# A change to a kernel

A Trainium2 kernel in Tile for eight cores. Each change is traced through the code before it is run; then its result is given, and at the end why.

## The inputs

From the reference program:

~~~python
D_MODEL = 1024
BATCH = 1
SEQ = 1024
DEPTH = 1
D_A = 512
D_B = 512
N_HEADS = 8
HEAD_DIM = 64
D_C = N_HEADS * HEAD_DIM
CONV_WIDTH = 31
CHUNK = 128
N_GROUPS_B = 4
GROUP_DIM_B = D_B // N_GROUPS_B
Q_BLOCK = 128
N_BRANCHES = 3
EPS = 1e-6
SPLIT_SIZES = (N_BRANCHES * D_MODEL, 2 * D_A, D_A, 2 * D_B, D_B, D_C, D_C, D_C, D_C, N_HEADS)
N_IN = N_BRANCHES * D_MODEL + 3 * D_A + 3 * D_B + 4 * D_C + N_HEADS
kernel_name = "hybrid_gated_conformer_gmlp_fox"
_first_inputs = setup_float32
_narrow_inputs = setup_float32
~~~

The reference program's inputs, by name, type and shape, before any split over the cores:

~~~text
x: bfloat16 [1, 1024, 1024]
norm_g: bfloat16 [1, 1024]
w_in: bfloat16 [1, 1024, 8200]
b_gate: bfloat16 [1, 3072]
conv_w: bfloat16 [1, 31, 512]
conv_b: bfloat16 [1, 512]
conv_norm_g: bfloat16 [1, 512]
conv_norm_b: bfloat16 [1, 512]
w_a: bfloat16 [1, 512, 1024]
gmlp_norm_g: bfloat16 [1, 512]
w_s: bfloat16 [1, 4, 128, 128]
b_s: bfloat16 [1, 4, 128]
w_b: bfloat16 [1, 512, 1024]
q_norm_g: bfloat16 [1, 64]
k_norm_g: bfloat16 [1, 64]
b_f: bfloat16 [1, 8]
w_c: bfloat16 [1, 512, 1024]
w_out: bfloat16 [1, 1024, 1024]
~~~

## The kernel

This version passes the check below.

~~~python
import numpy as np
import ml_dtypes
import concourse.bass as bass
import concourse.tile as tile
from concourse import mybir
from concourse.libnrt import (
    PhysicalAddress,
    get_dma_mask_from_physical,
    logical_to_physical_core_id,
)
BF = mybir.dt.bfloat16
F32 = mybir.dt.float32
I32 = mybir.dt.int32
ALU = mybir.AluOpType
ACTF = mybir.ActivationFunctionType
AX = mybir.AxisListType
EPS = 1e-6
NEG = -1e30
ALL = ("core_a", "core_b", "hbm")
GROUPS = [list(range(8))]
LNEXP = "natural_log_exp_and_others"
EXPTANH = "exp_and_others"
_W = dict(I4=32, J0=36, J1=36, J2=36, J3=36, MS=128, MT=128, TRI=128, BLK=128, IND=4, UP=64, D4=4, D12=4)
_OFF = {}
_o = 0
for _n, _w in _W.items():
    _OFF[_n] = _o
    _o += _w
C_END = _o
C_SPLIT = _OFF["MS"]
def input_shard_spec():
    return {
        "x": (None, ALL, None),
        "conv_w": (None, None, ALL),
        "conv_b": (None, ALL),
        "conv_norm_g": (None, ALL),
        "conv_norm_b": (None, ALL),
        "gmlp_norm_g": (None, ALL),
        "w_a": (None, None, ALL),
        "w_b": (None, None, ALL),
        "w_c": (None, None, ALL),
        "w_s": (None, ("core_a", "core_b"), None, None),
        "b_s": (None, ("core_a", "core_b"), None),
        "b_f": (None, ALL),
    }
def _constants():
    c = np.zeros((128, C_END), np.float32)
    p = np.arange(128)[:, None]
    f = np.arange(128)[None, :]
    def put(n, a):
        c[:, _OFF[n]:_OFF[n] + _W[n]] = a
    put("MS", np.where(f > p, NEG, 0.0))
    put("MT", np.where(f < p, NEG, 0.0))
    put("TRI", p <= f)
    put("BLK", (p // 64 == f // 64) / 64.0)
    put("I4", (p % 32) == np.arange(32)[None, :])
    sh = np.arange(36)[None, :] // 4
    po = np.arange(36)[None, :] % 4
    for pi in range(4):
        put("J%d" % pi, 0.5 * (p == 30 - 4 * sh + pi - po) * (p <= 30))
    put("IND", (p // 32) == np.arange(4)[None, :])
    put("D4", (p < 4) * (p == np.arange(4)[None, :]))
    put("D12", (p < 12) * (p // 3 == np.arange(4)[None, :]))
    a = np.arange(8)
    put("UP", np.broadcast_to((a[None, :] < a[:, None]).reshape(1, 64), (128, 64)))
    return c.astype(ml_dtypes.bfloat16)
class _InOrder:
    def __init__(self, tc, eng):
        self._tc, self._eng, self._last = tc, eng, None
    def chain(self, ins):
        if self._last is not None:
            self._tc.add_manual_dep(
                ins, self._last.name,
                mybir.DependencyInfo(mybir.DependencyClass.NoSync, mybir.DependencyReason.SCHED_ONLY),
                reason="engine order")
        self._last = ins
    def __getattr__(self, name):
        fn = getattr(self._eng, name)
        def call(*a, **k):
            r = fn(*a, **k)
            self.chain(r.ins)
            return r
        return call
def _sync(tc, later, earlier, why):
    tc.add_manual_dep(
        later.ins, earlier.ins.name,
        mybir.DependencyInfo(mybir.DependencyClass.Sync, mybir.DependencyReason.DATA),
        reason=why,
    )
def kernel(tc, ins, outs):
    with tc.sbuf_pool(name="sb", bufs=1) as sb, tc.psum_pool(name="pw", bufs=4) as pw, \
            tc.psum_pool(name="pn", bufs=4) as pn:
        _body(tc, ins, outs, sb, pw, pn)
def _body(tc, ins, outs, sb, pw, pn):
    nc = tc.nc
    V, S, G, T, SP = (_InOrder(tc, e) for e in (nc.vector, nc.scalar, nc.gpsimd, nc.tensor, nc.sync))
    out = outs[0]
    w_in = ins["w_in"][0]
    def st(name, shape, dt=BF):
        return sb.tile(shape, dt, name=name, tag=name)
    def psw():
        return pw.tile([128, 512], F32, name="psw", tag="psw")
    def psn():
        return pn.tile([128, 512], F32, name="psn", tag="psn")
    mm = T.matmul
    def rsqrt_cols(E, name, dst, v):
        n = v.shape[1]
        y = st(name + "_y", [128, n], F32)
        a = st(name + "_a", [128, n], F32)
        hv = st(name + "_h", [128, n], F32)
        E.tensor_scalar(out=y[:].bitcast(I32), in0=v.bitcast(I32), scalar1=-0.5, scalar2=float(0x5F3759DF),
                        op0=ALU.mult, op1=ALU.add)
        E.tensor_scalar(out=hv[:], in0=v, scalar1=-0.5, scalar2=None, op0=ALU.mult)
        for i in range(2):
            E.tensor_tensor(out=a[:], in0=y[:], in1=y[:], op=ALU.mult)
            E.tensor_tensor(out=a[:], in0=a[:], in1=hv[:], op=ALU.mult)
            E.tensor_scalar(out=a[:], in0=a[:], scalar1=1.5, scalar2=None, op0=ALU.add)
            E.tensor_tensor(out=dst if i == 1 else y[:], in0=a[:], in1=y[:], op=ALU.mult)
    xs = st("xs", [128, 1024])
    S.dma_start(out=xs[:], in_=ins["x"][0])
    pid = nc.sync.partition_id()
    idt = st("idt", [128, 128])
    S.dma_start(out=idt[:], in_=nc.inline_tensor(np.eye(128).astype(ml_dtypes.bfloat16), name="ident")[:, :])
    ident = idt[:]
    ngr = st("ngr", [8, 128])
    S.dma_start(out=ngr[:], in_=ins["norm_g"][0].rearrange("(k p) -> k p", p=128))
    S.preload_act_table_set(LNEXP)
    def wload(dst, off, n):
        return SP.dma_start(
            out=dst, in_=w_in[:, bass.ds(off + pid * n, n)].rearrange("(k p) c -> p k c", p=128))
    def sec(s):
        return 3072 + 512 * s
    U_, G_, ZA, UB, VB, ZB, Q_, K_, VV, CZ = range(10)
    w_qk = st("w_qk", [128, 8, 128])
    w_vv = st("w_vv", [128, 8, 129])
    w_ug = st("w_ug", [128, 8, 128])
    w_zz = st("w_zz", [128, 8, 128])
    w_uc = st("w_uc", [128, 8, 128])
    w_g = st("w_g", [128, 8, 3, 128])
    wload(w_ug[:, :, 0:64], sec(U_), 64)
    wload(w_ug[:, :, 64:128], sec(G_), 64)
    wload(w_vv[:, :, 0:64], sec(VB), 64)
    wload(w_vv[:, :, 64:128], sec(VV), 64)
    SP.dma_start(out=w_vv[:, :, 128:129], in_=w_in[:, bass.ds(8192 + pid, 1)].rearrange("(k p) c -> p k c", p=128))
    cst = st("cst", [128, C_END])
    consts = nc.inline_tensor(_constants(), name="consts")
    def C(n, rows=slice(0, 128)):
        return cst[rows, _OFF[n]:_OFF[n] + _W[n]]
    par = st("par", [128, 12])
    for i, n in enumerate(("conv_b", "conv_norm_g", "conv_norm_b")):
        if i == 2:
            SP.dma_start(out=cst[:, 0:C_SPLIT], in_=consts[:, 0:C_SPLIT])
            cw = st("cw", [31, 64])
            SP.dma_start(out=cw[:], in_=ins["conv_w"][0])
            wsr = st("wsr", [128, 128])
            SP.dma_start(out=wsr[:], in_=ins["w_s"][0, 0])
        for g in range(2):
            SP.dma_start(out=par[:, 2 * i + g:2 * i + g + 1], in_=ins[n][0:1, 32 * g:32 * g + 32].to_broadcast([4, 32]))
    SP.dma_start(out=par[:, 6:7], in_=ins["gmlp_norm_g"][0:1, :].to_broadcast([2, 64]))
    SP.dma_start(out=par[0:64, 7:8], in_=ins["q_norm_g"][0].rearrange("(c u) -> c u", u=1))
    SP.dma_start(out=par[64:128, 7:8], in_=ins["k_norm_g"][0].rearrange("(c u) -> c u", u=1))
    SP.dma_start(out=par[:, 8:9], in_=ins["b_f"][0:1, :].to_broadcast([128, 1]))
    SP.dma_start(out=par[:, 9:12], in_=ins["b_gate"][0].rearrange("(g c p) -> g c p", g=3, p=128)[
        :, bass.ds(pid, 1), :].rearrange("g c p -> p (g c)"))
    SP.dma_start(out=cst[:, C_SPLIT:], in_=consts[:, C_SPLIT:])
    bsb = st("bsb", [128, 128])
    SP.dma_start(out=bsb[:], in_=ins["b_s"][0].to_broadcast([128, 128]))
    hT = st("hT", [128, 8, 1024])
    vall = st("vall", [128, 8, 8], F32)
    call = st("call", [128, 8, 16], F32)
    exA = [st("exA%d" % c, [128, 8, 256]) for c in range(2)]
    exB = [st("exB%d" % c, [128, 8, 256]) for c in range(2)]
    exC = [st("exC%d" % c, [128, 8, 256]) for c in range(2)]
    mr = [st("mr%d" % i, [128, 8, n]) for i, n in enumerate((64, 32, 32))]
    ev = [st("ev%d" % o, [128, 8, 256]) for o in range(4)]
    warm = st("warm", [128, 512])
    V.memset(warm[:], 0.0)
    ones = st("ones", [128, 128])
    V.memset(ones[:], 1.0)
    qx = st("qx", [128, 1024])
    kx = st("kx", [128, 1024])
    V.memset(qx[64:96, :], 0.0)
    V.memset(qx[64:76, :], 1.0)
    epsc = st("epsc", [128, 1], F32)
    V.memset(epsc[:], EPS)
    shared = [hT[:], vall[:], call[:], ] + [t[:] for t in exA + exB + exC + mr + ev]
    with tc.collective(replica_groups=GROUPS, shared_outs=shared, sems=20) as cc:
        sem = list(cc.sems)
        nsem = [0]
        def new_sem():
            nsem[0] += 1
            return sem[nsem[0] - 1]
        class Batch:
            def __init__(self):
                self.sem, self.inc, self.acq = new_sem(), 0, []
            def send(self, dst, src, acq, **kw):
                self.inc += cc.remote_dma_broadcast_einops(dst, src, remote_sem=self.sem, **kw)
                self.acq.append(acq)
                trig = cc.last_trigger
                G.chain(trig.ins)
                return trig
            def done(self):
                cc.wait_inc(self.sem, self.inc, acquire=self.acq)
        def send(dst, src, acq, **kw):
            b = Batch()
            trig = b.send(dst, src, acq, **kw)
            b.done()
            return trig
        wps = psn()
        def warmup(n, wps=wps):
            for _ in range(n):
                mm(wps[:], lhsT=warm[:, 0:128], rhs=warm[:], start=True, stop=True)
        warmup(6)
        ngp = psn()
        mm(ngp[:, 0:8], lhsT=ngr[:], rhs=idt[0:8, 0:8], start=True, stop=True)
        warmup(3)
        ssa = st("ssa", [128, 2], F32)
        junk = st("junk", [128, 1024])
        S.activation(out=junk[:, 0:512], in_=xs[:, 0:512], func=ACTF.Square, accum_out=ssa[:, 0:1])
        V.tensor_tensor_reduce(out=junk[:, 512:1024], in0=xs[:, 512:1024], in1=xs[:, 512:1024], scale=1.0 / 1024,
                               scalar=EPS, op0=ALU.mult, op1=ALU.add, accum_out=ssa[:, 1:2])
        rx = st("rx", [128, 2], F32)
        ng = st("ng", [128, 8], F32)
        V.tensor_copy(ng[:], ngp[:, 0:8])
        S.activation(out=rx[:, 0:1], in_=ssa[:, 0:1], func=ACTF.Ln, scale=1.0 / 1024, bias=ssa[:, 1:2])
        S.activation(out=rx[:, 1:2], in_=rx[:, 0:1], func=ACTF.Exp, scale=-0.5)
        diag = st("diag", [128, 128])
        V.tensor_scalar(out=diag[:], in0=ident, scalar1=rx[:, 1:2], scalar2=None, op0=ALU.mult)
        S.preload_act_table_set(EXPTANH)
        hTl = st("hTl", [128, 8, 128])
        trig = []
        for k in range(8):
            tp = psw()
            mm(tp[:, 0:128], lhsT=xs[:, k * 128:(k + 1) * 128], rhs=diag[:], start=True, stop=True)
            V.tensor_scalar(out=hTl[:, k, :], in0=tp[:, 0:128], scalar1=ng[:, k:k + 1], scalar2=None, op0=ALU.mult)
            if k in (0, 1, 2, 3, 5, 6):
                bt = Batch()
            trig.append(bt.send(hT[:, k, :].rearrange("p (r t) -> p r t", r=8), hTl[:, k, :], hT[:, k, :],
                                repeat="R p t -> S p R t"))
            if k in (0, 1, 2, 4, 5, 7):
                bt.done()
        warmup(2)
        d = wload(w_qk[:, :, 0:64], sec(Q_), 64)
        _sync(tc, d, trig[7], "behind the gather of h")
        wload(w_qk[:, :, 64:128], sec(K_), 64)
        wload(w_uc[:, :, 0:64], sec(UB), 64)
        wload(w_uc[:, :, 64:128], sec(CZ), 64)
        wload(w_zz[:, :, 0:64], sec(ZA), 64)
        wload(w_zz[:, :, 64:128], sec(ZB), 64)
        wload(w_g[:, :, 0, :], 0, 128)
        u_ps, g_ps = psw(), psw()
        vv_ps = [psn(), psn(), psw()]
        def by_phase(p, w, k):
            for g in range(2):
                for ph in range(4):
                    mm(p[32 * ph:32 * ph + 32, 256 * g:256 * g + 256], lhsT=w[:, k, 32 * g:32 * g + 32],
                       rhs=hT[:, k, ph:1024:4], start=(k == 0 and g == 0), stop=(k == 7 and g == 1))
        def by_half(p, w, k):
            for h in range(2):
                mm(p[64 * h:64 * h + 64, :], lhsT=w[:, k, :], rhs=hT[:, k, h * 512:(h + 1) * 512],
                   start=(k == 0), stop=(k == 7))
        def first_ug(ks):
            for k in ks:
                by_phase(g_ps, w_ug[:, :, 64:128], k)
                by_phase(u_ps, w_ug[:, :, 0:64], k)
        def first_vv(ks):
            for k in ks:
                for t in range(8):
                    mm(vv_ps[t // 3][:, (t % 3) * 129:(t % 3) * 129 + 129], lhsT=hT[:, k, t * 128:(t + 1) * 128],
                       rhs=w_vv[:, k, :], start=(k == 0 and t % 3 == 0), stop=(k == 7 and t in (2, 5, 7)))
        first_ug((0,))
        first_vv((0, 1, 2))
        first_ug((1, 2, 3, 4))
        first_vv((3, 4))
        prm = psn()
        mm(prm[:, 128:256], lhsT=wsr[:], rhs=ident, start=True, stop=True)
        first_vv((5, 6, 7))
        for pi in range(4):
            for g in range(2):
                mm(prm[32 * pi:32 * pi + 32, 36 * g:36 * g + 36], lhsT=cw[:, 32 * g:32 * g + 32],
                   rhs=C("J%d" % pi, slice(0, 31)), start=True, stop=True)
        cwt = st("cwt", [128, 72])
        V.tensor_copy(cwt[:], prm[:, 0:72])
        wsT = st("wsT", [128, 128])
        pf = st("pf", [128, 12], F32)
        V.tensor_copy(pf[:], par[:])
        hf = st("hf", [128, 12], F32)
        V.tensor_scalar(out=hf[:], in0=pf[:], scalar1=0.5, scalar2=None, op0=ALU.mult)
        hq = st("hq", [128, 1], F32)
        V.tensor_scalar(out=hq[:], in0=pf[:, 7:8], scalar1=0.125, scalar2=None, op0=ALU.mult)
        gng = pf[:, 6:7]
        d12 = st("d12", [12, 4], F32)
        G.tensor_copy(d12[:], C("D12", slice(0, 12)))
        dg = st("dg", [128, 72, 32])
        G.tensor_tensor(out=dg[:], in0=cwt[:].unsqueeze(2).to_broadcast([128, 72, 32]),
                        in1=C("I4").unsqueeze(1).to_broadcast([128, 72, 32]), op=ALU.mult)
        app = st("app", [128, 2, 264])
        G.memset(app[:, :, 0:8], 0.0)
        vx = st("vx", [128, 8, 65])
        G.memset(vx[:, :, 64:65], 1.0)
        G.memset(kx[64:96, :], 0.0)
        G.memset(kx[96:100, :], 1.0)
        msw = st("msw", [128, 512])
        G.memset(msw[:, 0:384], 0.0)
        G.tensor_copy(msw[:, 384:512], C("MS"))
        first_ug((5, 6, 7))
        vb = st("vb", [128, 8, 64])
        vsq = st("vsq", [128, 8, 64], F32)
        fx = st("fx", [128, 8], F32)
        pvs = []
        for b in range(3):
            n = 3 if b < 2 else 2
            pvs.append((vv_ps[b][:, 0:n * 129].rearrange("p (t c) -> p t c", c=129), slice(3 * b, 3 * b + n)))
        for pv, tt in pvs:
            V.tensor_scalar(out=fx[:, tt], in0=pv[:, :, 128], scalar1=pf[:, 8:9], scalar2=None, op0=ALU.add)
        fa = st("fa", [128, 8], F32)
        fe = st("fe", [128, 8], F32)
        fl = st("fl", [128, 8], F32)
        V.scalar_tensor_tensor(out=fa[:], in0=fx[:], scalar=-1.0, in1=fx[:], op0=ALU.mult, op1=ALU.max)
        tg = st("tg", [128, 2, 256])
        S.activation(out=tg[:], in_=g_ps[:].rearrange("p (g q) -> p g q", g=2), func=ACTF.Tanh, scale=0.5)
        V.scalar_tensor_tensor(out=app[:, :, 8:264], in0=tg[:], scalar=1.0, in1=u_ps[:].rearrange("p (g q) -> p g q", g=2),
                               op0=ALU.add, op1=ALU.mult)
        S.preload_act_table_set(LNEXP)
        S.activation(out=fe[:], in_=fa[:], func=ACTF.Exp, scale=-1.0)
        S.activation(out=fl[:], in_=fe[:], func=ACTF.Ln, bias=1.0)
        for pv, tt in pvs:
            V.tensor_copy(vb[:, tt, :], pv[:, :, 0:64])
        for pv, tt in pvs:
            S.activation(out=vsq[:, tt, :], in_=pv[:, :, 0:64], func=ACTF.Square)
        l2 = st("l2", [128, 2, 8], F32)
        lr = st("lr", [128, 2, 8], F32)
        l3 = st("l3", [128, 3, 2, 8])
        lfm = st("lfm", [128, 8, 8], F32)
        V.scalar_tensor_tensor(out=l2[:, 0, :], in0=fx[:], scalar=0.0, in1=fl[:], op0=ALU.min, op1=ALU.subtract)
        V.tensor_tensor(out=lfm[:], in0=l2[:, 0, :].unsqueeze(1).to_broadcast([128, 8, 8]),
                        in1=C("UP").rearrange("p (j i) -> p j i", i=8), op=ALU.mult)
        V.tensor_reduce(out=l2[:, 1, :], in_=lfm[:], axis=AX.X, op=ALU.add)
        V.tensor_copy(l3[:, 0], l2[:])
        V.tensor_tensor(out=lr[:], in0=l2[:], in1=l3[:, 0], op=ALU.subtract)
        V.tensor_copy(l3[:, 1], lr[:])
        V.tensor_tensor(out=l3[:, 2], in0=lr[:], in1=l3[:, 1], op=ALU.subtract)
        V.tensor_tensor(out=wsT[:], in0=prm[:, 128:256], in1=C("TRI"), op=ALU.mult)
        vst = st("vst", [128, 8], F32)
        V.tensor_reduce(out=vst[:], in_=vsq[:], axis=AX.X, op=ALU.add)
        tv = send(vall[:], vst[:], vall[:], repeat="R p f -> S p R f")
        for pv, tt in pvs:
            S.activation(out=vx[:, tt, 0:64], in_=pv[:, :, 64:128], func=ACTF.Copy)
        qk_ps = [psw(), psw()]
        for h in range(2):
            for k in range(8):
                mm(qk_ps[h][:], lhsT=w_qk[:, k, :], rhs=hT[:, k, h * 512:(h + 1) * 512], start=(k == 0), stop=(k == 7))
        sqk = st("sqk", [128, 1024])
        rqk = st("rqk", [128, 1024], F32)
        for h in range(2):
            S.activation(out=sqk[:, h * 512:(h + 1) * 512], in_=qk_ps[h][:], func=ACTF.Square)
        cps2 = psn()
        def conv(ss):
            for i in ss:
                g, s = divmod(i, 9)
                mm(cps2[:, 256 * g:256 * g + 256], lhsT=dg[:, 36 * g + 4 * s:36 * g + 4 * s + 4, :].rearrange("p j c -> p (j c)"),
                   rhs=app[:, g, 8 - s:264 - s], start=(s == 0), stop=(s == 8))
        conv(range(0, 6))
        cps = psn()
        for i in range(3):
            mm(cps[:, 0:8], lhsT=C("TRI"), rhs=l3[:, i, 0, :], start=(i == 0), stop=False)
        for i in range(3):
            mm(cps[:, 0:8], lhsT=ones[:], rhs=l3[:, i, 1, :], start=False, stop=(i == 2))
        ssp = [psn(), psn()]
        conv(range(6, 9))
        mm(ssp[0][:], lhsT=C("BLK"), rhs=sqk[:, 0:512], start=True, stop=True)
        conv(range(9, 12))
        mm(ssp[1][:], lhsT=C("BLK"), rhs=sqk[:, 512:1024], start=True, stop=True)
        for h in range(2):
            S.activation(out=rqk[:, h * 512:(h + 1) * 512], in_=ssp[h][:], func=ACTF.Ln, bias=epsc[:])
            S.activation(out=rqk[:, h * 512:(h + 1) * 512], in_=rqk[:, h * 512:(h + 1) * 512], func=ACTF.Exp, scale=-0.5)
        cd = st("cd", [128, 8, 3])
        c2 = st("c2", [128, 8], F32)
        V.tensor_scalar(out=cd[:, :, 0], in0=cps[:, 0:8], scalar1=-1.0, scalar2=None, op0=ALU.mult)
        V.scalar_tensor_tensor(out=c2[:], in0=cps[:, 0:8], scalar=-1.0, in1=cd[:, :, 0], op0=ALU.mult, op1=ALU.subtract)
        V.tensor_copy(cd[:, :, 1], c2[:])
        V.tensor_tensor(out=cd[:, :, 2], in0=c2[:], in1=cd[:, :, 1], op=ALU.subtract)
        cdp = [cps[0:12, 128 + 128 * h:256 + 128 * h] for h in range(2)]
        for h in range(2):
            mm(cdp[h], lhsT=cd[:, 4 * h:4 * h + 4, :].rearrange("p j s -> p (j s)"), rhs=ident, start=True, stop=True)
        conv(range(12, 18))
        V.tensor_tensor(out=kx[64:76, 0:512].rearrange("p (j q) -> p j q", j=4),
                        in0=cdp[0].unsqueeze(1).to_broadcast([12, 4, 128]),
                        in1=C("D12", slice(0, 12)).unsqueeze(2).to_broadcast([12, 4, 128]), op=ALU.mult)
        for h in range(2):
            r = slice(h * 512, (h + 1) * 512)
            V.scalar_tensor_tensor(out=qx[0:64, r], in0=qk_ps[h][0:64, :], scalar=hq[0:64, 0:1],
                                   in1=rqk[0:64, r], op0=ALU.mult, op1=ALU.mult)
            V.scalar_tensor_tensor(out=kx[0:64, r], in0=qk_ps[h][64:128, :], scalar=pf[64:128, 7:8],
                                   in1=rqk[64:128, r], op0=ALU.mult, op1=ALU.mult)
        csb = st("csb", [128, 2, 256])
        csq = st("csq", [128, 2, 256])
        for g in range(2):
            S.activation(out=csb[:, g, :], in_=cps2[:, 256 * g:256 * g + 256], func=ACTF.Identity, bias=pf[:, g:g + 1])
        for j in range(4):
            S.activation(out=kx[64:76, 512 + j * 128:512 + (j + 1) * 128], in_=cdp[1], func=ACTF.Copy,
                         scale=d12[:, j:j + 1])
        S.preload_act_table_set(EXPTANH)
        rv = st("rv", [128, 8], F32)
        rvi = st("rvi", [128, 8], F32)
        vh = st("vh", [128, 4, 2, 64])
        def tree8(E, name, src, n):
            t4 = st(name + "4", [128, 4, n], F32)
            t2 = st(name + "2", [128, 2, n], F32)
            t1 = st(name + "1", [128, n], F32)
            E.tensor_tensor(out=t4[:], in0=src[:, 0:4, :], in1=src[:, 4:8, :], op=ALU.add)
            E.tensor_tensor(out=t2[:], in0=t4[:, 0:2, :], in1=t4[:, 2:4, :], op=ALU.add)
            E.tensor_tensor(out=t1[:], in0=t2[:, 0, :], in1=t2[:, 1, :], op=ALU.add)
            return t1
        rvs = tree8(G, "rvs", vall, 8)
        G.tensor_scalar(out=rv[:], in0=rvs[:], scalar1=1.0 / 512, scalar2=EPS, op0=ALU.mult, op1=ALU.add)
        rsqrt_cols(G, "rv", rvi[:], rv[:])
        for h in range(2):
            G.tensor_tensor(out=vh[:, :, h, :], in0=vb[:, 4 * h:4 * h + 4, :],
                            in1=rvi[:, 4 * h:4 * h + 4].unsqueeze(2).to_broadcast([128, 4, 64]), op=ALU.mult)
        V.tensor_tensor(out=csq[:], in0=csb[:], in1=csb[:], op=ALU.mult)
        cz_ps, ub_ps = psw(), psw()
        for k in range(8):
            by_half(cz_ps, w_uc[:, :, 64:128], k)
        for k in range(8):
            by_half(ub_ps, w_uc[:, :, 0:64], k)
        stp = psn()
        for m in range(2):
            for i, src in enumerate((csb, csq)):
                for g in range(2):
                    mm(stp[:, 8 * m + 4 * i:8 * m + 4 * i + 4], lhsT=src[:, g, m * 128:(m + 1) * 128], rhs=C("IND"),
                       start=(g == 0), stop=(g == 1))
        cstat = st("cstat", [128, 16], F32)
        V.tensor_copy(cstat[:], stp[:, 0:16])
        ts = send(call[:], cstat[:], call[:], repeat="R p f -> S p R f")
        d = wload(w_g[:, :, 1, :], 1024, 128)
        _sync(tc, d, tv, "behind the gmlp statistics")
        wload(w_g[:, :, 2, :], 2048, 128)
        w_abc = [st("w_%s" % n, [128, 4, 128]) for n in "abc"]
        for i, (n, wt) in enumerate(zip("bac", (w_abc[1], w_abc[0], w_abc[2]))):
            src = ins["w_" + n][0].rearrange("(r q j) c -> q r j c", q=4, j=16)
            for q in range(4):
                d = SP.dma_start(out=wt[:, q, :], in_=src[q])
                if i == 0 and q == 0:
                    _sync(tc, d, ts, "behind the conv statistics")
        wo = st("wo", [128, 8, 1024])
        for k in range(8):
            SP.dma_start(out=wo[:, k, :], in_=ins["w_out"][0, k * 128:(k + 1) * 128, :])
        xr = [st("xr%d" % i, [128, 512 if i == 0 else 256]) for i in range(3)]
        for i, (p0, n) in enumerate(((0, 64), (64, 32), (96, 32))):
            nb = 128 // n
            for b in range(nb):
                w = 1024 // nb
                SP.dma_start(out=xr[i][n * b:n * b + n, :], in_=ins["x"][0, p0:p0 + n, b * w:b * w + w])
        ubs = st("ubs", [128, 512])
        tcz = st("tcz", [128, 512])
        czs = st("czs", [128, 512])
        scz = st("scz", [128, 512])
        S.activation(out=tcz[:], in_=cz_ps[:], func=ACTF.Tanh, scale=0.5)
        S.activation(out=czs[:], in_=cz_ps[:], func=ACTF.Copy)
        S.activation(out=ubs[:], in_=ub_ps[:], func=ACTF.Copy)
        nm = st("nm", [128, 8])
        nm1 = st("nm1", [128, 4], F32)
        junk2 = st("junk2", [128, 512])
        def scores(i):
            w = 128 * (i + 1)
            for lo in range(0, w, 512):
                n = min(512, w - lo)
                p = psn()
                mm(p[:, 0:n], lhsT=qx[0:76, i * 128:(i + 1) * 128], rhs=kx[0:76, lo:lo + n], start=True, stop=True)
                if lo + n < w:
                    V.tensor_reduce(out=nm1[:, i - 4:i - 3], in_=p[:, 0:n], axis=AX.X, op=ALU.max, negate=True)
                else:
                    V.tensor_tensor_reduce(out=junk2[:, 0:n], in0=p[:, 0:n], in1=msw[:, 512 - n:512], scale=-1.0,
                                           scalar=nm1[:, i - 4:i - 3] if lo else 3e38, op0=ALU.add, op1=ALU.min,
                                           accum_out=nm[:, i:i + 1])
        def maxrow(h):
            p = psn()
            mm(p[0:4, 0:128], lhsT=nm[:, 4 * h:4 * h + 4], rhs=ident, start=True, stop=True)
            V.tensor_tensor(out=qx[96:100, h * 512:(h + 1) * 512].rearrange("p (j q) -> p j q", j=4),
                            in0=p[0:4, 0:128].unsqueeze(1).to_broadcast([4, 4, 128]),
                            in1=C("D4", slice(0, 4)).unsqueeze(2).to_broadcast([4, 4, 128]), op=ALU.mult)
        qxv = qx[0:100, :].rearrange("p (r c t) -> p r c t", r=8, c=2)
        packs = ((0,), (1, 7), (2, 6), (3, 5), (4,))
        poff = {}
        off = 0
        for j in (0, 1, 2, 6, 3, 4, 5, 7):
            off += 64 * (j % 2)
            poff[j] = off
            off += (8 - j) * 64
        pt = [st("pt%d" % c, [128, off]) for c in range(2)]
        for c in range(2):
            for j in (1, 3, 5, 7):
                G.memset(pt[c][:, poff[j] - 64:poff[j]], 0.0)
        def probs(c, fill=()):
            for n_, pk in enumerate(packs):
                for f in fill[n_:n_ + 1]:
                    f()
                p = psn()
                o = 0
                for j in pk:
                    n = (8 - j) * 64
                    mm(p[:, o:o + n].rearrange("p (r t) -> p r t", t=64), lhsT=kx[0:100, j * 128:(j + 1) * 128],
                       rhs=qxv[:, j:8, c, :], start=True, stop=False)
                    mm(p[:, o:o + 64], lhsT=ident, rhs=cst[:, _OFF["MT"] + 64 * c:_OFF["MT"] + 64 * c + 64], start=False, stop=True)
                    o += n
                if pk[0] % 2:
                    o = 0
                    for j in pk:
                        n = (8 - j) * 64
                        S.activation(out=pt[c][:, poff[j]:poff[j] + n], in_=p[:, o:o + n], func=ACTF.Exp)
                        o += n
                else:
                    S.activation(out=pt[c][:, poff[pk[0]]:poff[pk[0]] + o], in_=p[:, 0:o], func=ACTF.Exp)
        rden = [st("rden%d" % c, [128, 4], F32) for c in range(2)]
        on = [st("on%d" % c, [128, 2, 2, 64]) for c in range(2)]
        oc = [st("oc%d" % c, [128, 4, 64]) for c in range(2)]
        def attend(c):
            po = psn()
            pov = po[:, 0:260].rearrange("p (i d) -> p i d", d=65)
            for i in range(4):
                for j in range(2 * i + 2):
                    o = poff[j] + (2 * i - j) * 64
                    mm(pov[:, i, :], lhsT=pt[c][:, o:o + 128], rhs=vx[:, j, :],
                       start=(i == 0 and j == 0), stop=(i == 3 and j == 7))
            V.reciprocal(out=rden[c][:], in_=pov[:, :, 64])
            V.tensor_tensor(out=on[c][:].rearrange("p i h d -> p h i d"), in0=pov[:, :, 0:64].rearrange("p (h i) d -> p h i d", h=2),
                            in1=rden[c][:].rearrange("p (h i) -> p h i", h=2).unsqueeze(3).to_broadcast([128, 2, 2, 64]), op=ALU.mult)
        def attend_out(c):
            p = psn()
            for i in range(2):
                mm(p[:, i * 128:i * 128 + 128], lhsT=on[c][:, i, :, :].rearrange("p h d -> p (h d)"), rhs=ident, start=True, stop=True)
            V.tensor_tensor(out=oc[c][:], in0=p[:, 0:256].rearrange("p (r t) -> p r t", r=4),
                            in1=scz[:].rearrange("p (r c t) -> p r c t", r=4, c=2)[:, :, c, :], op=ALU.mult)
        wide = [st("wide%d" % i, [128, 8, 32]) for i in range(3)]
        def ln_cols():
            ct = tree8(G, "ct", call, 16)
            ctv = ct[:].rearrange("p (m s h) -> p m s h", m=2, s=2)
            t8 = [st("ln%d" % i, [128, 8], F32) for i in range(3)]
            tv_ = [t[:].rearrange("p (m h) -> p m h", h=4) for t in t8]
            rt = float(np.sqrt(512.0))
            G.tensor_tensor(out=tv_[0], in0=ctv[:, :, 0, :], in1=ctv[:, :, 0, :], op=ALU.mult)
            G.tensor_scalar(out=t8[0][:], in0=t8[0][:], scalar1=-1.0 / 512, scalar2=None, op0=ALU.mult)
            G.tensor_tensor(out=tv_[1], in0=ctv[:, :, 1, :], in1=tv_[0], op=ALU.add)
            G.tensor_scalar(out=t8[1][:], in0=t8[1][:], scalar1=0.0, scalar2=512 * EPS, op0=ALU.max, op1=ALU.add)
            rsqrt_cols(G, "rs", t8[2][:], t8[1][:])
            G.tensor_scalar(out=wide[0][:], in0=t8[2][:].unsqueeze(2).to_broadcast([128, 8, 32]), scalar1=rt, scalar2=None, op0=ALU.mult)
            rb = wide[0][:, :, 0].rearrange("p (m h) -> p m h", h=4)
            G.tensor_tensor(out=tv_[0], in0=ctv[:, :, 0, :], in1=rb, op=ALU.mult)
            G.tensor_scalar(out=t8[0][:], in0=t8[0][:], scalar1=-1.0 / 512, scalar2=None, op0=ALU.mult)
            G.tensor_copy(wide[1][:], t8[0][:].unsqueeze(2).to_broadcast([128, 8, 32]))
            G.tensor_tensor(out=wide[2][:], in0=t8[0][:].unsqueeze(2).to_broadcast([128, 8, 32]), in1=wide[1][:], op=ALU.subtract)
        def ln_bcast():
            wv = [w[:].rearrange("p (m h) c -> p m (h c)", h=4) for w in wide]
            rsb, nbb = psn(), psn()
            for m in range(2):
                o = slice(m * 128, (m + 1) * 128)
                mm(rsb[:, o], lhsT=wv[0][:, m, :], rhs=ident, start=True, stop=True)
            for m in range(2):
                o = slice(m * 128, (m + 1) * 128)
                mm(nbb[:, o], lhsT=wv[1][:, m, :], rhs=ident, start=True, stop=False)
                mm(nbb[:, o], lhsT=wv[2][:, m, :], rhs=ident, start=False, stop=True)
            return rsb, nbb
        def ln_apply(rsb, nbb):
            t1 = st("t1", [128, 2, 256], F32)
            t2 = st("t2", [128, 2, 256])
            ty = st("ty", [128, 2, 256])
            yy = st("yy", [128, 2, 256])
            V.tensor_tensor(out=t1[:], in0=csb[:], in1=rsb[:, 0:256].unsqueeze(1).to_broadcast([128, 2, 256]), op=ALU.mult)
            V.tensor_tensor(out=t2[:], in0=t1[:], in1=nbb[:, 0:256].unsqueeze(1).to_broadcast([128, 2, 256]), op=ALU.add)
            V.scalar_tensor_tensor(out=sza[:], in0=tza[:], scalar=1.0, in1=za_ps[:], op0=ALU.add, op1=ALU.mult)
            for g in range(2):
                S.activation(out=ty[:, g, :], in_=t2[:, g, :], func=ACTF.Tanh, scale=hf[:, 2 + g:3 + g], bias=hf[:, 4 + g:5 + g])
                V.tensor_scalar(out=yy[:, g, :], in0=t2[:, g, :], scalar1=hf[:, 2 + g:3 + g], scalar2=hf[:, 4 + g:5 + g], op0=ALU.mult, op1=ALU.add)
            V.tensor_tensor(out=yy[:], in0=yy[:], in1=sza[:].rearrange("p (g q) -> p g q", g=2), op=ALU.mult)
            for c in range(2):
                tv_, yv_ = (t[:].rearrange("p g (r c t) -> p g r c t", r=8, c=2)[:, :, :, c, :] for t in (ty, yy))
                for g in range(2):
                    V.scalar_tensor_tensor(out=aac[c][:, g, :].rearrange("p (r t) -> p r t", r=8), in0=tv_[:, g], scalar=1.0,
                                           in1=yv_[:, g], op0=ALU.add, op1=ALU.mult)
        def spread(dst, src, batch):
            return batch.send(dst[:], src, dst[:], repeat="R (i j) m -> S (R j) i m", sizes={"j": 16})
        tgate = st("tgate", [128, 3, 2, 512])
        hv = hT[:].rearrange("p k (r c t) -> p k r c t", r=8, c=2)
        class Gate:
            def __init__(self, g, c):
                self.g, self.c, self.k, self.p = g, c, 0, psw()
            def step(self, n):
                for k in range(self.k, self.k + n):
                    mm(self.p[:].rearrange("p (r t) -> p r t", r=8), lhsT=w_g[:, k, self.g, :], rhs=hv[:, k, :, self.c, :],
                       start=(k == 0), stop=(k == 7))
                self.k += n
            def act(self):
                S.activation(out=tgate[:, self.g, self.c, :], in_=self.p[:], func=ACTF.Tanh, scale=0.5,
                             bias=hf[:, 9 + self.g:10 + self.g])
        def gate(g, c):
            x_ = Gate(g, c)
            x_.step(8)
            x_.act()
        za_ps, zb_ps = psw(), psw()
        tza = st("tza", [128, 512])
        tzb = st("tzb", [128, 512])
        sza = st("sza", [128, 512])
        szb = st("szb", [128, 512])
        ubz = st("ubz", [128, 512])
        def idle():
            pass
        ln_cols()
        aac = [st("aa%d" % c, [128, 2, 128]) for c in range(2)]
        bbc = [st("bb%d" % c, [128, 4, 64]) for c in range(2)]
        for i in range(4):
            scores(i)
        g00 = Gate(0, 0)
        g00.step(4)
        scores(4)
        g00.step(4)
        scores(5)
        g00.act()
        g10 = Gate(1, 0)
        g10.step(4)
        scores(6)
        g10.step(4)
        maxrow(0)
        scores(7)
        g10.act()
        for k in range(8):
            by_phase(za_ps, w_zz[:, :, 0:64], k)
        S.activation(out=tza[:], in_=za_ps[:], func=ACTF.Tanh, scale=0.5)
        rsb, nbb = ln_bcast()
        maxrow(1)
        g20 = Gate(2, 0)
        g01 = Gate(0, 1)
        def z_gates():
            ln_apply(rsb, nbb)
            for k in range(8):
                by_half(zb_ps, w_zz[:, :, 64:128], k)
            S.activation(out=tzb[:], in_=zb_ps[:], func=ACTF.Tanh, scale=0.5)
        def mix():
            mxp = psn()
            for n in range(4):
                mm(mxp[:, n * 128:(n + 1) * 128], lhsT=vh[:, n, :, :].rearrange("p h c -> p (h c)"), rhs=wsT[:], start=True, stop=True)
            mxs = st("mxs", [128, 512], F32)
            V.scalar_tensor_tensor(out=mxs[:].rearrange("p (n t) -> p n t", n=4), in0=mxp[:].rearrange("p (n t) -> p n t", n=4),
                                   scalar=gng, in1=bsb[:].unsqueeze(1).to_broadcast([128, 4, 128]), op0=ALU.mult, op1=ALU.add)
            V.scalar_tensor_tensor(out=szb[:], in0=tzb[:], scalar=1.0, in1=zb_ps[:], op0=ALU.add, op1=ALU.mult)
            V.tensor_tensor(out=ubz[:], in0=ubs[:], in1=szb[:], op=ALU.mult)
            for c in range(2):
                V.tensor_tensor(out=bbc[c][:], in0=mxs[:].rearrange("p (r c t) -> p r c t", r=4, c=2)[:, :, c, :],
                                in1=ubz[:].rearrange("p (r c t) -> p r c t", r=4, c=2)[:, :, c, :], op=ALU.mult)
            V.scalar_tensor_tensor(out=scz[:], in0=tcz[:], scalar=1.0, in1=czs[:], op0=ALU.add, op1=ALU.mult)
        probs(0, (idle, idle, z_gates, idle, idle))
        mix()
        g20.step(4)
        attend(0)
        bt = Batch()
        spread(exA[0], aac[0][:].rearrange("p g q -> p (g q)"), bt)
        spread(exB[0], bbc[0][:].rearrange("p r t -> p (r t)"), bt)
        bt.done()
        bt1 = Batch()
        spread(exA[1], aac[1][:].rearrange("p g q -> p (g q)"), bt1)
        probs(1, (idle, idle, lambda: g20.step(4), lambda: attend_out(0), lambda: g01.step(2)))
        bt = Batch()
        spread(exC[0], oc[0][:].rearrange("p r t -> p (r t)"), bt)
        bt.done()
        g20.act()
        g01.step(6)
        g01.act()
        bt = bt1
        spread(exB[1], bbc[1][:].rearrange("p r t -> p (r t)"), bt)
        attend(1)
        g11 = Gate(1, 1)
        g11.step(3)
        attend_out(1)
        spread(exC[1], oc[1][:].rearrange("p r t -> p (r t)"), bt)
        bt.done()
        pieces = ((0, 0, 64), (1, 0, 32), (1, 32, 32))
        vA = [e[:].rearrange("p (f b) (g r t) -> p f b g r t", f=4, b=2, g=2, r=8) for e in exA]
        vB = [e[:].rearrange("p (h q) (r t) -> p h q r t", h=2, r=4) for e in exB]
        vC = [e[:].rearrange("p (h q) (r t) -> p h q r t", h=2, r=4) for e in exC]
        gv = tgate[:].rearrange("p g c (r t) -> p g c r t", r=8)
        mb = [[st("mb%d_%d" % (i, g), [128, 8, pc_[2]]) for g in range(3)] for i, pc_ in enumerate(pieces)]
        mab = [st("mab%d" % i, [128, 8, pc_[2]]) for i, pc_ in enumerate(pieces)]
        mg = [st("mg%d" % i, [128, 8, pc_[2]]) for i, pc_ in enumerate(pieces)]
        def gated(i, g, y):
            c, t0, tn = pieces[i]
            V.scalar_tensor_tensor(out=mb[i][g][:], in0=gv[:, g, c, :, t0:t0 + tn], scalar=1.0,
                                   in1=y[:, 0:8 * tn].rearrange("p (r t) -> p r t", r=8), op0=ALU.add, op1=ALU.mult)
        def y_ab(i):
            c, t0, tn = pieces[i]
            yb = psw()
            ybv = yb[:, 0:8 * tn].rearrange("p (h r t) -> p h r t", h=2, r=4)
            for q in range(4):
                mm(ybv, lhsT=w_abc[1][:, q, :], rhs=vB[c][:, :, q, :, t0:t0 + tn], start=(q == 0), stop=(q == 3))
            ya = psw()
            yav = ya[:, 0:8 * tn].rearrange("p (r t f) -> p f r t", r=8, f=4)
            for q in range(4):
                g, b = divmod(q, 2)
                mm(yav, lhsT=w_abc[0][:, q, :], rhs=vA[c][:, :, b, g, :, t0 // 4:(t0 + tn) // 4], start=(q == 0), stop=(q == 3))
            gated(i, 1, yb)
            gated(i, 0, ya)
            V.tensor_tensor(out=mab[i][:], in0=mb[i][0][:], in1=mb[i][1][:], op=ALU.add)
        def y_c(i):
            c, t0, tn = pieces[i]
            yc = psw()
            for q in range(4):
                mm(yc[:, 0:8 * tn].rearrange("p (h r t) -> p h r t", h=2, r=4), lhsT=w_abc[2][:, q, :],
                   rhs=vC[c][:, :, q, :, t0:t0 + tn], start=(q == 0), stop=(q == 3))
            gated(i, 2, yc)
            V.tensor_tensor(out=mg[i][:], in0=mab[i][:], in1=mb[i][2][:], op=ALU.add)
            send(mr[i][:], mg[i][:], mr[i][:], rearrange="R p S t -> S p R t")
        def project_out(i, o, lo, n):
            tn = pieces[i][2]
            nb = 128 // tn
            op = psw()
            for k in range(8):
                for b in range(nb):
                    at = b * (1024 // nb) + lo
                    mm(op[tn * b:tn * b + tn, 0:n], lhsT=mr[i][:, k, :], rhs=wo[:, k, at:at + n], start=(k == 0), stop=(k == 7))
            V.scalar_tensor_tensor(out=ev[o][:, 0, :], in0=op[:, 0:n], scalar=0.25, in1=xr[i][:, lo:lo + n],
                                   op0=ALU.mult, op1=ALU.add)
            deliver(i, o, lo, n)
        def deliver(i, o, lo, n):
            sm = new_sem()
            for arm in tc.SwitchCoreId([mybir.EngineType.Pool], n=128):
                r = arm.logical % 8
                base = arm.logical - r
                root = logical_to_physical_core_id(base)
                dst = PhysicalAddress.from_phys(root)
                mask = get_dma_mask_from_physical(arm.pa.phys, root)
                tot = sum(bin(get_dma_mask_from_physical(logical_to_physical_core_id(base + q), root)).count("1") for q in range(1, 8))
                if r == 0:
                    cc.wait_inc(sm, tot, acquire=[ev[o][:]])
                else:
                    cc.remote_dma(ev[o][:, r, :], ev[o][:, 0, :], remote_sem=sm, pid=dst.pnc, routing_id=dst.rid, dma_engine_mask=mask)
        def store(i, o, lo, n):
            c, t0, tn = pieces[i]
            nb = 128 // tn
            rows = out[0].rearrange("(r p) f -> p r f", p=128)[64 * c + t0:64 * c + t0 + tn]
            for b in range(nb):
                at = b * (1024 // nb) + lo
                SP.dma_start(out=rows[:, :, at:at + n], in_=ev[o][tn * b:tn * b + tn, :, :])
        y_ab(0)
        y_c(0)
        g11.step(5)
        g11.act()
        g21 = Gate(2, 1)
        g21.step(4)
        g21.step(4)
        g21.act()
        y_ab(1)
        y_c(1)
        project_out(0, 0, 0, 256)
        y_ab(2)
        y_c(2)
        project_out(0, 1, 256, 256)
        project_out(1, 2, 0, 256)
        project_out(2, 3, 0, 256)
        with tc.If(pid == 0):
            if True:
                store(0, 0, 0, 256)
                store(0, 1, 256, 256)
                store(1, 2, 0, 256)
                store(2, 3, 0, 256)
~~~

## The check

Each version is built for the chip and then run in the instruction-level simulator with its race detector on. The run must end, and the outputs must be finite and agree with the reference within bounds. A version can fail by a data race, a semaphore race, a deadlock, NaN or inf, wrong values, a read of memory that it has not written, or a refusal by the build. The simulator fills memory that was never written with NaN and refuses most reads of bytes that still belong to an earlier tile. Tile gives a tile its slot at its first write; tiles of one tag take their slots in the order in which the code first writes them, while other ready work may be reordered; a deadlock over slots is found when the kernel is built.

## Change 1, to the kernel above

~~~diff
--- before.py
+++ after.py
@@ -20,7 +20,7 @@
 GROUPS = [list(range(8))]
 LNEXP = "natural_log_exp_and_others"
 EXPTANH = "exp_and_others"
-_W = dict(I4=32, J0=36, J1=36, J2=36, J3=36, MS=128, MT=128, TRI=128, BLK=128, IND=4, UP=64, D4=4, D12=4)
+_W = dict(I4=32, J0=36, J1=36, J2=36, J3=36, MS=128, TRI=128, BLK=128, IND=4, UP=64, D4=4, D12=4)
 _OFF = {}
 _o = 0
 for _n, _w in _W.items():
@@ -50,7 +50,6 @@
     def put(n, a):
         c[:, _OFF[n]:_OFF[n] + _W[n]] = a
     put("MS", np.where(f > p, NEG, 0.0))
-    put("MT", np.where(f < p, NEG, 0.0))
     put("TRI", p <= f)
     put("BLK", (p // 64 == f // 64) / 64.0)
     put("I4", (p % 32) == np.arange(32)[None, :])
@@ -501,8 +500,7 @@
                 for j in pk:
                     n = (8 - j) * 64
                     mm(p[:, o:o + n].rearrange("p (r t) -> p r t", t=64), lhsT=kx[0:100, j * 128:(j + 1) * 128],
-                       rhs=qxv[:, j:8, c, :], start=True, stop=False)
-                    mm(p[:, o:o + 64], lhsT=ident, rhs=cst[:, _OFF["MT"] + 64 * c:_OFF["MT"] + 64 * c + 64], start=False, stop=True)
+                       rhs=qxv[:, j:8, c, :], start=True, stop=True)
                     o += n
                 if pk[0] % 2:
                     o = 0
@@ -512,6 +510,10 @@
                         o += n
                 else:
                     S.activation(out=pt[c][:, poff[pk[0]]:poff[pk[0]] + o], in_=p[:, 0:o], func=ACTF.Exp)
+                for j in pk:
+                    at = slice(poff[j], poff[j] + 64)
+                    G.affine_select(out=pt[c][:, at], in_=pt[c][:, at], pattern=[[1, 64]], base=64 * c, channel_multiplier=-1,
+                                    compare_op=ALU.is_ge, fill=0.0)
         rden = [st("rden%d" % c, [128, 4], F32) for c in range(2)]
         on = [st("on%d" % c, [128, 2, 2, 64]) for c in range(2)]
         oc = [st("oc%d" % c, [128, 4, 64]) for c in range(2)]
@@ -629,6 +631,7 @@
         rsb, nbb = ln_bcast()
         maxrow(1)
         g20 = Gate(2, 0)
+        g20.step(4)
         g01 = Gate(0, 1)
         def z_gates():
             ln_apply(rsb, nbb)
@@ -651,6 +654,7 @@
         probs(0, (idle, idle, z_gates, idle, idle))
         mix()
         g20.step(4)
+        g20.act()
         attend(0)
         bt = Batch()
         spread(exA[0], aac[0][:].rearrange("p g q -> p (g q)"), bt)
@@ -658,12 +662,11 @@
         bt.done()
         bt1 = Batch()
         spread(exA[1], aac[1][:].rearrange("p g q -> p (g q)"), bt1)
-        probs(1, (idle, idle, lambda: g20.step(4), lambda: attend_out(0), lambda: g01.step(2)))
+        probs(1, (idle, idle, lambda: g01.step(4), idle, lambda: attend_out(0)))
         bt = Batch()
         spread(exC[0], oc[0][:].rearrange("p r t -> p (r t)"), bt)
         bt.done()
-        g20.act()
-        g01.step(6)
+        g01.step(4)
         g01.act()
         bt = bt1
         spread(exB[1], bbc[1][:].rearrange("p r t -> p (r t)"), bt)
~~~

### Trace

1. Hunks in order.
 - `_W` loses `MT=128`, so `cst` narrows by 128 bf16 columns and later offsets shift.
 - `put("MT", ...)` is removed.
 - In `probs`, the score matmul becomes `start=True, stop=True`, and the identity matmul that added the mask is removed.
 - After the Exp writes, one `G.affine_select` per `j` runs in place on `pt[c][:, poff[j]:poff[j]+64]`.
 - `g20.step(4)` is added before `g01 = Gate(0, 1)`.
 - `g20.act()` moves before `attend(0)`.
 - The fills of `probs(1)` change, and `g01` splits 4+4 instead of 2+6.

2. Constants. I4 takes 32 columns and J0..J3 take 144, so `_OFF["MS"]` and `C_SPLIT` stay 176. Then TRI is at 304, BLK 432, IND 560, UP 564, D4 628, D12 632, and C_END is 636. Both `cst` loads use `C_SPLIT` symbolically, and the tile's width is `C_END`. The only reader of `_OFF["MT"]` was the removed matmul. `msw` reads `C("MS")`, which stays. Every column still has a writer.

3. Gate counts. Is any gate stepped past k=7? g20 takes 4 before `probs(0)` and 4 after `mix()`, giving k=0..3 and 4..7. g01 takes 4 in the third fill of `probs(1)` and 4 after it. Both reach `stop=(k == 7)` before `act()`. `w_g[:, :, 2, :]` is loaded much earlier in the SP chain. The `act` for g20 writes `tgate[:, 2, 0, :]`, first read in `y_c(0)`.

4. PSUM slots of `psw`, four buffers. First writes now run g00, g10, za_ps, g20, zb_ps, g01, g11. When g20 takes the fourth slot, cz_ps and ub_ps are already drained by the three S activations `tcz`, `czs` and `ubs`, chained before. zb_ps needs the slot of g00, whose `act()` precedes in the S chain. g01 needs the slot of g10, also drained by `act()`. g11 needs the slot of za_ps, freed by the `sza` operation in `ln_apply`. No release sits behind its own waiter. The open g20 group owns a whole bank, so the `start` flags of zb or the score tiles cannot clear its bits.

5. `psn` slots. `probs` takes one per pack, released by the Exps. The fill `attend_out(0)` now comes before pack `(4,)`, index 4. It takes one tile, drained by V into `oc[0]`. `on[0]` was written in `attend(0)`, before `probs(1)`. The `exC[0]` spread follows `probs(1)`, so `oc[0]` has its writer.

6. Accumulation flags. For pack (1,7), j=1 writes columns 0..447 and j=7 writes 448..511 of one bank. The second `start=True` clears the bits of the bank, not the data, and no further accumulation lands on the first region. The sums stay intact.

7. Mask predicate. The select keeps where `64*c - p + t >= 0`. For c=0, p=0, t=0 the value is 0, kept. For c=0, p=127, t=63 it is -64, filled with 0. For c=1, p=64, t=0 it is 0, kept. For c=1, p=127, t=63 it is 0, kept. Partition p is key 128j+p and the first 64 columns are queries 128j+64c+t. This is the old `f < p` mask. For j=7, the last trip, `8-j` is 1, so the 64 columns are the whole block.

8. Engine rules and ordering. `pt` is SBUF and bf16, so GpSimd may access it. The Exp is a tracked write on ScalarE, the select is a tracked read and write on Pool, and `attend(c)` reads afterwards on TensorE. Tile generates those waits. The zero columns `poff[j]-64:poff[j]` for odd j are disjoint. Consecutive selects touch disjoint columns, so the lack of a barrier between Q7 cores does no harm.

9. Pool chain. Selects of `probs(0)` sit before the `exA[0]` trigger, and selects of `probs(1)` sit between the `exA[1]` and `exC[0]` triggers. Their inputs depend on T and S work that does not need `exC[0]`. Every core sends `exA` and `exB` before reaching that point. No cycle appears.

10. What does Exp now see? Formerly -1e30 was added before it, giving 0 at future keys. Now the raw score enters. Rows 64..76 add the difference of cumulative log-forget values: `cd` holds `-c` per key, and rows 96..100 subtract a row maximum taken with `msw`, over causal keys only. The row maximum contains the c term of the causal key that wins it, so a future key gets that key's c less `c_k`, plus the difference of two query-key products; for query 0, whose only causal key is its own, the first part is `c_q - c_k`.

11. Is that bounded? `l2[:, 0, :]` is `min(fx,0) - ln(1+exp(-|fx|))`, always negative, so c falls with position and `c_q - c_k` is positive for k > q. At c=0, t=0, p=127 it is the sum of 127 terms. At fx near 0 each is 0.693, about 88; with unit spread of fx the mean is about 0.81, about 102. fp32 exp overflows at about 88.7, and bf16 has the same exponent range. Such a value becomes +Inf in `pt`. A strongly positive `b_f` would shrink it: at fx=2 the sum is about 16. The drawn values of `b_f` and `w_in` are not printed.

12. Does the select repair it? It runs after the Exp has written `pt`. A replacement by fill would give 0 downstream, so the output could be finite, but the Inf exists on the way. The printed design keeps masks at -1e30, masks the maximum carefully, and carries `-c` in three bf16 parts. That fits large |c| and so large positive differences.

13. Weighing. Slots, counts, predicate, ordering and offsets hold. The one serious exposure is the Exp over unmasked future keys in the diagonal blocks. With forget logits around zero it overflows in the first pack of `probs(0)`, j=0, which would be met before anything else. With a large positive forget bias, and if the difference of the query-key products stays small too, the version would pass, the select closing the mask. The forecast is Inf on the way, with real uncertainty because the bias draw is not shown.

Verdict before the run: it produces NaN or inf (chance of passing: 42 in 100).

### Result

The version produced NaN or inf.

~~~text
concourse.bass_interp.WorkerFailure: Worker process crashed during simulation: 1 (exit code 1), 2 (exit code 1), 3 (exit code 1), 4 (exit code 1), 5 (exit code 1), 6 (exit code 1), 7 (exit code 1), 8 (exit code 1)
Worker 1 raised bass_rust.NonfiniteError: dt.float32@psn_918_set:[[512, 128], [1, 512]]_acted has 88 nonfinite elements, 0.13427734375%
(The other workers' errors are in this exception's `raised`, and on stderr.)
~~~

## Trying a fix

Steps 11 and 12 found it: 88 nonfinite elements in 128 x 512 of an fp32 `psn` tile are the 0.134% printed, future keys overflowing Exp before the Pool select. A bound must come before Exp; GpSimd cannot read PSUM, so VectorE supplies it.

~~~diff
--- before.py
+++ after.py
@@ -503,4 +503,5 @@
                        rhs=qxv[:, j:8, c, :], start=True, stop=True)
                     o += n
+                V.tensor_scalar(out=p[:, 0:o], in0=p[:, 0:o], scalar1=60.0, scalar2=None, op0=ALU.min)
                 if pk[0] % 2:
                     o = 0
~~~

Causal scores lie near or below zero after the row maximum, give or take its bf16 rounding, so a bound of 60 leaves them alone. Future keys give at most exp(60), about 1e26, finite in bf16, and the select zeroes them. The new VectorE operation reads only matmuls issued before it and precedes the Exp, so no slot cycle forms. The remaining risk is an unseen fault in the select or the exchange order. Chance of passing: 86 in 100.

The patched version passed the check.

The run confirms that an upper bound ahead of the Exp, with the select kept, satisfies the check; the patched version was not run on a chip. It cures the fault: no future key's exponent can exceed 60. The select already replaces these entries, so the bound changes no value that `attend` reads as long as the causal scores stay below 60; what it removes is the Inf that the check refuses. Every pack's Exp now waits for a VectorE pass over all its columns. Bounding only the first 64 columns of each `j` should also do, since only they hold future keys (not run); 60 itself was not tested against other bounds.

## Why change 1 failed

The deciding rule comes from the message and the arithmetic: a nonfinite activation result stops the run, even if it is overwritten later. Before the change, `MT`'s -1e30 was already in the sum when Exp read it, so Exp gave 0.

On a chip only the checker objects, as far as the printed code shows: `fill=0.0` replaces every future-key entry before `attend` reads `pt` (not run).

The trace in hindsight. The forecast before the first run was right, and step 11 decided it. Step 9 is false in "Every core sends `exA` and `exB` before reaching that point": `exB[1]` is sent after `probs(1)` and after the `exC[0]` send. Step 7 is false in calling j=7 "the last trip": it runs in the second pack, `(1, 7)`, and the last pack is `(4,)`. Step 10 is false in its ranges: "Rows 64..76" are 64 to 75, and "rows 96..100" are 96 to 99. The first of these rows add only the key's `-c`; the difference arises when the row maximum is subtracted. Step 13's "first pack of `probs(0)`, j=0" is a guess: the message fits `(2, 6)` too. Steps 11 and 13 left the drawn `b_f` open; the result settles that some exponent, the sum plus the product difference, overflows. The patched version keeps the select, the gate order and the Pool order of steps 3, 4, 7, 8 and 9, and its pass bears out their conclusions within the check.

To carry over. When a mask moves from before an Exp to after it, make sure that the masked entries' exponent stays below overflow, by a bound or by an argument from the data. A subtracted maximum that excludes them does not ensure it, and the simulator rejects an Inf even when a later select would erase it.
